# A change to a kernel

A Trainium2 kernel in Tile. Each change is traced through the code before it is run; then its result is given, and at the end why.

## The inputs

From the reference program:

~~~python
D_MODEL = 1024
BATCH = 1
SEQ = 512
DEPTH = 1
D_RNN = 1024
RNN_BLOCKS = 4
RNN_BW = D_RNN // RNN_BLOCKS
CONV_W = 4
LRU_C = 8.0
ATT_GROUPS = ((128, 1), (512, 4), (2048, 16))
N_GROUPS = len(ATT_GROUPS)
ATT_HEADS = 8
ATT_HEAD_DIM = 64
ATT_W = ATT_HEADS * ATT_HEAD_DIM
ATT_BLOCK = 128
OFF_XR = 0
OFF_YR = OFF_XR + D_RNN
OFF_Q = OFF_YR + D_RNN
OFF_K = OFF_Q + N_GROUPS * ATT_W
OFF_V = OFF_K + N_GROUPS * ATT_W
OFF_GA = OFF_V + N_GROUPS * ATT_W
OFF_GB = OFF_GA + D_MODEL
N_IN = OFF_GB + D_MODEL
N_EXPERTS = 32
TOP_K = 4
D_FF = D_MODEL
SWIGLU_ALPHA = 1.702
SWIGLU_LIMIT = 7.0
MOE_BLOCK = 128
PLE_DIM = 256
ALPHA = (2.0 * DEPTH) ** 0.25
BETA = (8.0 * DEPTH) ** -0.25
LN_EPS = 1e-5
kernel_name = 'hybrid_rglru_dilated_attn_moe_deepnorm'
_first_inputs = setup_inputs
_narrow_inputs = setup_inputs
~~~

The reference program's inputs, by name, type and shape:

~~~text
x: float32 [1, 512, 1024]
p: float32 [1, 1, 512, 256]
w_in: float32 [1, 1024, 8704]
conv_w: float32 [1, 4, 1024]
conv_b: float32 [1, 1024]
w_rg: float32 [1, 4, 256, 256]
b_rg: float32 [1, 1024]
w_ig: float32 [1, 4, 256, 256]
b_ig: float32 [1, 1024]
lru_lambda: float32 [1, 1024]
w_rnn_out: float32 [1, 1024, 1024]
w_att_out: float32 [1, 512, 1024]
w_out: float32 [1, 1024, 1024]
ln1_g: float32 [1, 1024]
ln1_b: float32 [1, 1024]
w_router: float32 [1, 1024, 32]
b_router: float32 [1, 32]
w_gate: float32 [1, 32, 1024, 1024]
b_gate: float32 [1, 32, 1024]
w_up: float32 [1, 32, 1024, 1024]
b_up: float32 [1, 32, 1024]
w_down: float32 [1, 32, 1024, 1024]
b_down: float32 [1, 32, 1024]
ln2_g: float32 [1, 1024]
ln2_b: float32 [1, 1024]
w_ple: float32 [1, 256, 1024]
w_ple_gate: float32 [1, 1024, 1024]
b_ple_gate: float32 [1, 1024]
ln3_g: float32 [1, 1024]
ln3_b: float32 [1, 1024]
~~~

## The kernel

This version passes the check below. Parts that the changes do not touch are left out, as marked.

~~~python
import math
from collections import deque
from contextlib import ExitStack
import concourse.bass as bass
import concourse.tile as tile
from concourse import mybir
from concourse.masks import make_identity
F32 = mybir.dt.float32
F32R = mybir.dt.float32r
BF16 = mybir.dt.bfloat16
I32 = mybir.dt.int32
U32 = mybir.dt.uint32
AF = mybir.ActivationFunctionType
OP = mybir.AluOpType
AX = mybir.AxisListType
PSUM = bass.MemoryType.PSUM
S = 512
D = 1024
KT = D // 128
R = 4
HEADS = 8
NG = 3
AW = 512
OFF_XR, OFF_YR, OFF_Q, OFF_K, OFF_V, OFF_GA, OFF_GB = 0, 1024, 2048, 3584, 5120, 6656, 7680
# ... lines 25 to 31 stand in the diff
class InOrder:
    def __init__(self, tc, engine):
        self.tc, self.engine, self.on = tc, engine, False
    def __getattr__(self, name):
        method = getattr(self.engine, name)
        def call(*args, **kw):
            ins = method(*args, **kw)
            return self.tc.keep_in_program_order(ins) if self.on else ins
        return call
class TwoBanks:
    def __init__(self, tiles):
        self.tiles = tiles
    def __getitem__(self, key):
        return self.tiles[key[1].start // 512]
def build(tc, a, out):
    nc = tc.nc
    V, A, T = [InOrder(tc, engine) for engine in (nc.vector, nc.scalar, nc.tensor)]
    G = nc.gpsimd
    w_in = a["w_in"][0]
    def hi_lo(hi, lo, src):
        A.activation(hi, src, AF.Copy)
        V.tensor_tensor(lo, src, hi.bitcast(F32), op=OP.subtract)
    def mm3(ps, lhs, rhs, first, last):
        T.matmul(ps, lhs[0], rhs[0], start=first, stop=False)
        T.matmul(ps, lhs[0], rhs[1], start=False, stop=False)
        T.matmul(ps, lhs[1], rhs[0], start=False, stop=last)
    stacks = []
    def stack():
        stacks.append(ExitStack())
        return stacks[-1]
    top = stack()
    const = top.enter_context(tc.tile_pool(name="const", bufs=1))
# ... lines 64 to 71 stand in the diff
    def w_load(parts, kt=KT):
        n = sum(p.shape[1] for p in parts)
        raw = wp.tile([128, kt, n], F32, name="wraw", bufs=2)
        c = 0
        for p in parts:
            m = p.shape[1]
            nc.sync.dma_start(raw[:, :, c:c + m], p.rearrange("(k p) n -> p k n", p=128))
            c += m
        return raw
    def w_split(raw, into=None):
        _, kt, n = raw.shape
        if into is None:
            into = [wp.tile([128, kt, n], F32R, name=name) for name in ("whi", "wlo")]
        hi, lo = into
        for k in range(0, kt, 4):
            c = slice(k, min(k + 4, kt))
            hi_lo(hi[:, c], lo[:, c], raw[:, c])
        return hi, lo
    def w_unit(parts, kt=KT, into=None):
        return w_split(w_load(parts, kt), into)
    def run_units(units):
        ws = [w_unit(*units[0][:2])]
        for n, (_, _, use) in enumerate(units):
            if n + 1 < len(units):
                ws.append(w_unit(*units[n + 1][:2]))
            use(ws[n])
    bgu = const.tile([128, D], F32R, name="bgu")
# ... lines 99 to 101 left out
    xth = xtp.tile([128, KT, S], F32R, name="xth")
    xtl = xtp.tile([128, KT, S], F32R, name="xtl")
    x_v = a["x"][0].rearrange("(r i) d -> i r d", r=R)
    out_v = out[0].rearrange("(r i) d -> i r d", r=R)
    def project(ps, w, m, ks=range(KT)):
        c = slice(m * 128, m * 128 + 128)
        for k in ks:
            mm3(ps, (w[0][:, k, c], w[1][:, k, c]), (xth[:, k], xtl[:, k]), k == 0, k == KT - 1)
# ... lines 110 to 115 left out
    ot = [o_tile(p) for p in range(4)]
    att = stack()
    ap_ = att.enter_context(tc.tile_pool(name="att", bufs=2))
    mk = att.enter_context(tc.tile_pool(name="mask", bufs=1))
    dr = att.enter_context(tc.tile_pool(name="attd", bufs=2, space=bass.MemoryType.DRAM))
    ps_p = att.enter_context(tc.tile_pool(name="psp", bufs=2, space=PSUM))
# ... lines 122 to 129 stand in the diff
        di = mt.tile([128, 256], I32, name="di")
        G.iota(di, pattern=[[-1, 256]], base=128, channel_multiplier=1)
        df = mt.tile([128, 256], F32, name="df")
        V.tensor_copy(df, di)
        d4 = mt.tile([128, 128], I32, name="d4")
        V.tensor_scalar(d4, di[:, 128:], 3, None, op0=OP.bitwise_and)
# ... lines 136 to 138 left out
        V.tensor_scalar(t0, df, 0.0, None, op0=OP.is_ge)
        V.tensor_scalar(mask12[:, 0], t0[:, 128:], 1.0, -NEG, op0=OP.subtract, op1=OP.mult)
        V.scalar_tensor_tensor(d4f, d4f, 0.0, t0[:, 128:], op0=OP.is_equal, op1=OP.mult)
        V.tensor_scalar(mask12[:, 1], d4f, 1.0, -NEG, op0=OP.subtract, op1=OP.mult)
        V.scalar_tensor_tensor(t0, df, 128.0, t0, op0=OP.is_le, op1=OP.mult)
        V.tensor_scalar(mask0, t0, 1.0, -NEG, op0=OP.subtract, op1=OP.mult)
# ... lines 145 to 148 left out
    def qkv_items(p, st):
        def cols(off, g, n=128):
            return w_in[:, off + g * AW + p * 128: off + g * AW + p * 128 + n]
        def to_q(g, ps):
            A.activation(st["q"][:, g], ps, AF.Copy)
        def to_k(g, ps):
            A.activation(st["k"][0:64, g, 0], ps[0:64], AF.Copy)
            V.tensor_copy(st["k"][64:128, g, 1], ps[64:128])
        def qk_item(n, ps=None):
            if n == 0:
                st["q"] = ap_.tile([128, NG, S], F32, name="q")
                st["k"] = ap_.tile([128, NG, 2, S], F32, name="k")
                G.memset(st["k"][64:128, :, 0], 0.0)
                G.memset(st["k"][0:64, :, 1], 0.0)
            todo = [(OFF_Q, 0, to_q), (OFF_Q, 1, to_q), (OFF_Q, 2, to_q),
                    (OFF_K, 0, to_k), (OFF_K, 1, to_k), (OFF_K, 2, to_k)]
            if ps is None:
# ... lines 166 to 168 left out
                project(ps, st["w"], n % (st["w"][0].shape[2] // 128))
            todo[n][2](todo[n][1], ps)
        def v_item(n, first):
            key = "v0" if first else "v12"
            if n == 0:
                st["w"] = w_unit([cols(OFF_V, 0, 256)] if first else [cols(OFF_V, 1), cols(OFF_V, 2)])
                st[key] = ap_.tile([128, R, 256], F32, name=key)
# ... lines 176 to 182 left out
        its = [lambda ps=None, n=n: qk_item(n, ps) for n in range(6)] + [lambda n=n: v_item(n, False) for n in (0, 2)]
# ... lines 184 to 195 left out
    def att_a(p, n, st):
# ... lines 197 to 200 left out
        lo = 0 if n else 128
# ... lines 202 to 211 left out
        for side, (s, mask, c) in enumerate(((s0, mask0, lo), (s12, mask12.rearrange("p a b -> p (a b)"), 0))):
# ... lines 213 to 217 left out
            for h in range(2):
                A.activation(m[:, h, c:], m[:, h, c:], AF.Exp, bias=nm[:, side, h:h + 1], scale=0.125,
                             accum_out=stat[:, side, n, 2 + h:3 + h])
# ... lines 221 to 230 left out
    def att_b(n, sm):
        pts = []
        for side in range(2):
            bs = range(2) if n or side else (1,)
            tp = ps_t.tile([128, 2, 2, 128], F32, name="pt")
# ... lines 236 to 238 left out
            pt = ap_.tile([128, 2, 2, 128], F32, name=f"pt{side}")
# ... lines 240 to 258 left out
    def att_d(p, st):
        own, other = st["st"], st["other"]
# ... lines 261 to 266 left out
        A.activation(e, e, AF.Exp, scale=0.125)
# ... lines 268 to 273 left out
        V.tensor_tensor(u, u, z[:, :, :, :, None].to_broadcast([128, 2, R, 2, 64]), op=OP.mult)
        oT = ps_o.tile([128, S], F32, name="oT")
        for side in range(2):
            for n in range(R):
                T.matmul(oT[:, (cls if side else blk)(n)], u[:, side, n].rearrange("p h d -> p (h d)"), ident,
                         start=side == 0 and n == 0, stop=side == 1 and n == R - 1)
        A.activation(ot[p], oT, AF.Copy)
    sts = [dict() for _ in range(4)]
    its = qkv_items(0, sts[0])
    for engine in (V, A, T):
        engine.on = True
    x4, raw = [], []
    for q in range(4):
        x4.append(gh_tile(q).rearrange("p a b -> p (a b)").rearrange("p (r c) -> p r c", r=R))
        nc.sync.dma_start(x4[q], x_v[:, :, q * 256:q * 256 + 256])
        if q == 0:
            raw.append(w_load([w_in[:, OFF_Q:OFF_Q + 128]]))
    raw.append(w_load([w_in[:, OFF_Q + AW:OFF_Q + AW + 128]]))
    for q in range(4):
        for kk in range(2):
            k = 2 * q + kk
            tp = ps_t.tile([128, S], F32, name="pt")
            for r in range(R):
                T.transpose(tp[:, r * 128:(r + 1) * 128], x4[q][:, r, kk * 128:kk * 128 + 128], ident)
            hi_lo(xth[:, k], xtl[:, k], tp)
        if q == 0:
            w = w_split(raw[0])
# ... lines 301 to 303 left out
    project(ps, w, 0, (KT - 2, KT - 1))
    gh = [gh_tile(n) for n in range(4)]
    sts[0]["w"] = w_split(raw[1])
    its[0](ps)
    for engine in (V, A, T):
        engine.on = False
    for it in its[1:]:
# ... lines 311 to 319 stand in the diff
            for _ in range(2):
                if fill:
                    fill.popleft()()
            if prev:
                att_c(*prev)
            pts = att_b(n, sm)
# ... lines 326 to 337 left out
    gates = [[mg_tile(j, c) for c in range(KT)] for j in range(2)]
    mgh, mgl = [None] * KT, [None] * KT
# ... lines 340 to 342 left out
    ghh = fp.tile([128, KT, S], F32R, name="ghh", bufs=1)
# ... lines 344 to 346 left out
    ps_g = mid_ps.enter_context(tc.tile_pool(name="psg", bufs=4, space=PSUM))
# ... lines 348 to 352 left out
    for n, name in enumerate(("conv_b", "b_rg", "b_ig", "lru_lambda")):
        nc.sync.dma_start(pr[32 + 8 * n:40 + 8 * n], a[name][0].rearrange("(c p) -> c p", p=128))
    tp = ps_g.tile([128, 64], F32, name="pg")
    T.transpose(tp, pr, ident[:64, :64])
    par = r1.tile([128, 8, 8], F32, name="par")
    V.tensor_copy(par.rearrange("p j c -> p (j c)"), tp)
# ... lines 359 to 391 left out
    def rnn_out(n, w):
# ... lines 393 to 396 left out
                ps = ps_g.tile([128, S], F32, name="pg")
# ... lines 398 to 400 left out
        V.tensor_tensor(g, g, xc[n], op=OP.mult)
# ... lines 402 to 404 left out
        A.activation(r, r, AF.Exp, scale=-2.0)
        A.activation(q, q, AF.Sqrt)
        V.scalar_tensor_tensor(q, r, 1.0, q, op0=OP.add, op1=OP.mult)
        V.tensor_tensor(q, q, g, op=OP.mult)
        for m in range(2):
            V.tensor_tensor_scan(q[:, m], r[:, m], q[:, m], 0.0, OP.mult, OP.add)
        V.tensor_tensor(q, gh[n], q, op=OP.mult)
        lo = gh_tile(n, F32R)
        hi_lo(ghh[:, 2 * n:2 * n + 2], lo, q)
        ghl.extend(lo[:, m] for m in range(2))
        if n == 0:
            for p in range(4):
                lo = (r if p < 2 else g)[:, p % 2]
# ... lines 418 to 459 left out
    def branch(w, u, src, g, after):
        kt = len(src[1])
        for m in range(2):
            c = slice(m * 128, m * 128 + 128)
            ps = ps_p.tile([128, S], F32, name="pp")
            for k in range(kt):
                mm3(ps, (w[0][:, k, c], w[1][:, k, c]), (src[0][:, k], src[1][k]), k == 0, k == kt - 1)
            V.tensor_tensor(g[2 * u + m], g[2 * u + m], ps, op=OP.mult)
            after(2 * u + m)
    def merge(c):
        g = fp.tile([128, S], F32, name="g")
        V.tensor_tensor(g, gates[0][c], gates[1][c], op=OP.add)
        mgh[c], mgl[c] = [mg_tile(j, c, F32R) for j in range(2)]
        hi_lo(mgh[c], mgl[c], g)
    units = []
    for u in range(4):
        units.append((cols(a["w_att_out"][0], u), 4, lambda w, u=u: branch(
            w, u, (oth, otl), gates[1], lambda c: None)))
    for u in range(4):
        units.append((cols(a["w_rnn_out"][0], u), KT, lambda w, u=u: branch(w, u, (ghh, ghl), gates[0], merge)))
# ... lines 480 to 484 left out
    ring = stack()
    w3 = ring.enter_context(tc.tile_pool(name="w3", bufs=1))
    wr_p = ring.enter_context(tc.tile_pool(name="ring", bufs=2))
    mo = stack()
    mp = mo.enter_context(tc.tile_pool(name="moe1", bufs=1))
    slots = {"wraw": (wp, 2), "ring": (wr_p, 4), "ringb": (wr_p, 2)}
    order = deque(["ring"] * 4 + ["ring2"] * 2 + ["wraw"] * 2 + ["ringb"] * 2)
    w_n = [0]
    def w_pair(shape):
        w_n[0] += 1
        pool = w3 if w_n[0] % 3 == 0 else wp
        return [pool.tile(shape, F32R, name=name) for name in ("whi", "wlo")]
    def slot(tag, shape, dt=F32):
        pool, m = slots[tag]
        return pool.tile(shape, dt, name=tag, tag=tag, bufs=m)
# ... lines 500 to 517 stand in the diff
    rt = x1_st.enter_context(tc.tile_pool(name="rt", bufs=2))
    acc = mp.tile([128, R, D], F32, name="acc")
    x1 = acc
    epst = mp.tile([128, 1], F32, name="epst")
    V.memset(epst, EPS)
    ps_r = ps_g
    def bcast(ap, shape):
        return ap.to_broadcast(shape)
    def row(src):
        return src.rearrange("(o d) -> o d", o=1)
    def norm(pool, x, st, g, b):
# ... lines 529 to 531 left out
        A.activation(rs, mv[:, 1:2], AF.Sqrt, bias=epst)
        V.scalar_tensor_tensor(x, x, mv[:, 0:1], g, op0=OP.subtract, op1=OP.mult)
        V.reciprocal(rs, rs)
        V.scalar_tensor_tensor(x, x, rs, b, op0=OP.mult, op1=OP.add)
    ln1 = x1p.tile([128, 2, D], F32, name="ln1")
    for j, name in enumerate(("ln1_g", "ln1_b")):
        nc.sync.dma_start(ln1[:, j], bcast(row(a[name][0]), [128, D]))
    for r in range(R):
        nc.sync.dma_start(x1[:, r], x_v[:, r])
    st1 = x1p.tile([128, R, 4, 6], F32, name="st1")
    wro = x1p.tile([128, KT, E], F32, name="wro")
    nc.sync.dma_start(wro, a["w_router"][0].rearrange("(p k) e -> p k e", k=KT))
    bro = x1p.tile([E, 1], F32, name="bro")
    nc.sync.dma_start(bro, a["b_router"][0].rearrange("(e o) -> e o", o=1))
    ie = x1p.tile([128, E], F32, name="ie")
# ... lines 547 to 567 stand in the diff
        xt1 = rt.tile([128, KT, 128], F32, name="xt1", bufs=1)
        xv = x1[:, r].rearrange("p (q k) -> p k q", k=KT)
        for j in range(2):
            tp = ps_r.tile([128, 4, 128], F32, name="pg")
            for k in range(4):
                T.transpose(tp[:, k], xv[:, 4 * j + k], ident)
            if j:
                V.tensor_copy(xt1[:, 4 * j:4 * j + 4], tp)
            else:
                A.activation(xt1[:, 4 * j:4 * j + 4], tp, AF.Copy)
        lp = ps_r.tile([E, 128], F32, name="pg")
        for k in range(KT):
            T.matmul(lp, wro[:, k], xt1[:, k], start=k == 0, stop=k == KT - 1)
        lT = rt.tile([E, 128], F32, name="lT")
        A.activation(lT, lp, AF.Identity, bias=bro)
        lq = ps_r.tile([128, E], F32, name="pg")
        T.transpose(lq, lT, ident[:E, :E])
        lg = rt.tile([128, E], F32, name="lg")
        V.tensor_copy(lg, lq)
        v8 = rt.tile([128, 8], F32, name="v8", bufs=R)
        i8 = rt.tile([128, 8], U32, name="i8")
        V.max(v8, lg)
        V.max_index(i8, v8, lg)
# ... lines 591 to 635 stand in the diff
        wo.append(w_unit(cols(a["w_out"][0], u), into=into))
    pw = w_unit([a["w_ple"][0]], kt=2, into=[slot("ringb", [128, 2, D], F32R) for _ in range(2)])
    p4 = slot("wraw", [128, R, PLE])
    nc.sync.dma_start(p4, a["p"][0, 0].rearrange("(r i) c -> i r c", r=R))
    pT = [x1p.tile([128, 2, S], F32R, name=f"pT{j}") for j in range(2)]
    for k in range(2):
        tp = ps_r.tile([128, S], F32, name="pg")
        for r in range(R):
            T.transpose(tp[:, r * 128:r * 128 + 128], p4[:, r, k * 128:k * 128 + 128], ident)
        hi_lo(pT[0][:, k], pT[1][:, k], tp)
    load_next(2)
    for r in range(R):
        t = slice(r * 128, r * 128 + 128)
        for u in range(4):
            c = slice(u * 256, u * 256 + 256)
            ps = ps_p.tile([128, 256], F32, name="pp")
            for k in range(KT):
                mm3(ps, (mgh[k][:, t], mgl[k][:, t]), (wo[u][0][:, k], wo[u][1][:, k]), k == 0, k == KT - 1)
            V.scalar_tensor_tensor(x1[:, r, c], x1[:, r, c], ALPHA, ps, op0=OP.mult, op1=OP.add)
            V.bn_stats(st1[:, r, u], x1[:, r, c])
        norm(x1p, x1[:, r], st1[:, r], ln1[:, 0], ln1[:, 1])
        A.dma_start(tab[t, 0:D], x1[:, r])
        if r:
            route(r - 1)
    mg_st.close()
# ... lines 661 to 682 stand in the diff
        T.transpose(tq, gd[:, r], ident)
        A.activation(gst[0:E, c], tq, AF.Copy)
        A.activation(gst[E:2 * E, c], tq, AF.Copy)
        V.tensor_tensor(gst[2 * E:3 * E, c], tq, gst[0:E, c].bitcast(F32), op=OP.subtract)
    pv = w_pair([128, 4, 512])
    for r in range(R):
        c = slice(r * 128, r * 128 + 128)
        for j in range(2):
# ... lines 691 to 694 left out
            A.activation(pv[j][:, r].bitcast(F32), ps, AF.Copy)
            nc.sync.dma_start(pled[c, h], pv[j][:, r].bitcast(F32))
    load_next(2)
    x1_st.close()
    mid_ps.close()
    wk_st = stack()
    mw = wk_st.enter_context(tc.tile_pool(name="mw", bufs=2))
    ps_g = wk_st.enter_context(tc.tile_pool(name="psg", bufs=1, space=PSUM))
    ps_u = wk_st.enter_context(tc.tile_pool(name="psu", bufs=1, space=PSUM))
# ... lines 704 to 709 stand in the diff
        v = src.rearrange("p (q k) -> p k q", k=KT)
        tp = ps_t.tile([128, KT, 128], F32, name="pt")
        for k in range(KT):
            T.transpose(tp[:, k], v[:, k], ident)
        for j in range(2):
            c = slice(4 * j, 4 * j + 4)
            if whole:
                A.activation(into[0][:, c], tp[:, c], AF.Copy)
# ... lines 718 to 758 stand in the diff
                load_next(1)
            if between:
                between(q)
    C7 = 7.0 / (1.0 + math.exp(-1.702 * 7.0))
# ... lines 763 to 782 stand in the diff
            A.activation(yh[:, h], ps[:, h], AF.Copy, scale=wt)
            V.scalar_tensor_tensor(yl[:, h], ps[:, h], wt, yh[:, h].bitcast(F32), op0=OP.mult, op1=OP.subtract)
        return yh, yl, put
    def down_mm(e, between=None):
        if e == E - 1:
            ps = ps_g.tile([128, D], F32, name="pg")
        else:
# ... lines 790 to 821 stand in the diff
            if e + 2 < E:
# ... lines 823 to 866 stand in the diff
                    times(ps, lhs, (-1, k))
                    if bias:
                        br = mw.tile([128, D], F32, name="yh", bufs=1)
                        nc.sync.dma_start(br, a[bias][0, de].to_broadcast([128, D]))
                        V.tensor_tensor(br, br, ps, op=OP.add)
                    if k == "g":
                        A.activation(h, br, AF.Gelu_apprx_sigmoid)
                    elif k == "u":
                        V.tensor_scalar(br, br, 7.0, -7.0, op0=OP.min, op1=OP.max)
                        V.tensor_scalar(br, br, 1.0, None, op0=OP.add)
                        V.scalar_tensor_tensor(h, h, C7, br, op0=OP.min, op1=OP.mult)
# ... lines 878 to 884 stand in the diff
    gather(1)
    index(2)
    gate_mm(0)
# ... lines 888 to 897 stand in the diff
    wg = []
    wgv = a["w_ple_gate"][0].rearrange("(p k) n -> p k n", k=KT)
    loads += [(E - 1, "d", q) for q in range(4)]
    for u in range(4):
        t = slot("ring2", WG) if u < 2 else w3.tile(WG, F32, name=("whi", "wlo")[u - 2])
        nc.sync.dma_start(t, wgv[:, :, u * 256:u * 256 + 256])
        wg.append(t)
        if u % 2:
            load_next(2)
    def ln_rows(names, tag):
        t = slot(tag, [128, 2, D])
        for j, name in enumerate(names):
            nc.sync.dma_start(t[:, j], bcast(row(a[name][0]), [128, D]))
        return t[:, 0], t[:, 1]
    def rows_of(src, tag):
        got = []
        for r in range(R):
            if r % 2 == 0:
                t = slot(tag, [128, 2, D])
# ... lines 917 to 923 stand in the diff
    lns.append(ln_rows(("ln3_g", "ln3_b"), "ring"))
    scratch = slot("ring", [128, 2, D])
    def wg_split(u):
        if u < 2:
            pair = [wp.tile(WG, F32R, name=name) for name in ("whi", "wlo")]
        elif u == 2:
            pair = [slot("ring2", WG, F32R) for _ in range(2)]
        else:
            pair = [w3.tile(WG, F32R, name="whi"), wg_lo]
        hi_lo(*pair, wg[u])
        wg[u] = pair
    def in_down(q):
# ... lines 936 to 952 stand in the diff
                bias_rows(sums[q][:, h], q, h)
# ... lines 954 to 963 stand in the diff
    st3 = mp.tile([128, 4, 6], F32, name="st3")
    def place_last(r):
        if r == 2:
            sums.append(ps_g.tile([128, D], F32, name="pg"))
        elif r == 3:
            sums.append(TwoBanks([ps_y.tile([128, 512], F32, name="py") for _ in HS]))
        for h in HS:
# ... lines 971 to 973 left out
            place(ps, E - 1, r, h, False, True)
    def mean(r, n):
        nm = rest[:, n, r, 0:1]
        V.tensor_tensor(nm, part[:, n, r, 0:1], part[:, n, r, 1:2], op=OP.add)
        V.tensor_scalar(nm, nm, -1.0 / D, None, op0=OP.mult)
    def add_sums(r):
        for j, h in enumerate(HS):
            V.tensor_tensor_reduce(acc[:, r, h], acc[:, r, h], sums[r][:, h], 1.0, 0.0, OP.add, OP.add,
                                   part[:, 0, r, j:j + 1])
        mean(r, 0)
    def norm_a(r, n):
        nm, sq, rs = [rest[:, n, r, j:j + 1] for j in range(3)]
        A.activation(scratch[:, 0], acc[:, r], AF.Square, bias=nm, accum_out=sq)
        V.scalar_tensor_tensor(scratch[:, 1], acc[:, r], nm, lns[n][0], op0=OP.add, op1=OP.mult)
    def norm_b(r, n):
        sq, rs = [rest[:, n, r, j:j + 1] for j in (1, 2)]
        A.activation(rs, sq, AF.Sqrt, scale=1.0 / D, bias=epst)
        V.reciprocal(rs, rs)
        V.scalar_tensor_tensor(acc[:, r], scratch[:, 1], rs, lns[n][1], op0=OP.mult, op1=OP.add)
    def columns(r, u, ps, x):
        hi, lo = wg[u]
        T.matmul(ps, selb[96:128], bdn[96:128, u * 256:u * 256 + 256], start=True, stop=False)
        for k in range(KT):
            mm3(ps, (x[0][:, k], x[1][:, k]), (hi[:, k], lo[:, k]), False, k == KT - 1)
    def embed(r, ps, c, g, **kw):
        A.activation(g[:, c], ps, AF.Sigmoid)
        V.tensor_tensor(g[:, c], g[:, c], plev[r][:, c], op=OP.mult)
        V.scalar_tensor_tensor(acc[:, r, c], acc[:, r, c], ALPHA, g[:, c], op0=OP.mult, op1=OP.add, **kw)
    def embed_block(r):
        g = mw.tile([128, D], F32, name="sg", bufs=1)
# ... lines 1004 to 1018 left out
    for r in range(R - 1):
        pss.append((ps_g if r % 2 else ps_u).tile([128, D], F32, name="pg" if r % 2 else "pu"))
# ... lines 1021 to 1037 left out
    ps4 = [ps_g.tile([128, D], F32, name="pg"), ps_t.tile([128, D], F32, name="pt")]
    ps4 = [ps[:, 0:256] for ps in ps4 + [ps_y.tile([128, 512], F32, name="py") for _ in range(2)]]
# ... lines 1040 to 1046 left out
            g = mw.tile([128, D], F32, name="sg", bufs=1)
# ... lines 1048 to 1077 left out
~~~

## The check

Each version is built for the chip and then run in the instruction-level simulator with its race detector on. The run must end, and the outputs must be finite and agree with the reference within bounds. A version can fail by a data race, a semaphore race, a deadlock, NaN or inf, wrong values, a read of memory that it has not written, or a refusal by the build. The simulator fills memory that was never written with NaN and refuses most reads of bytes that still belong to an earlier tile. Tile gives a tile its slot at its first write; tiles of one tag take their slots in the order in which the code first writes them, while other ready work may be reordered; a deadlock over slots is found when the kernel is built.

## Change 1, to the kernel above

~~~diff
--- before.py
+++ after.py
@@ -25,7 +25,7 @@
 E = 32
 TOP = 4
 PLE = 256
-TAB = D + E
+SM = 64
 ALPHA = 2.0 ** 0.25
 EPS = 1e-5
 NEG = -1e30
@@ -64,8 +64,9 @@
     ident = const.tile([128, 128], F32, name="ident")
     make_identity(nc, ident)
     dram = top.enter_context(tc.tile_pool(name="dram", bufs=1, space=bass.MemoryType.DRAM))
-    tab = dram.tile([S, TAB], F32, name="tab")
-    ybuf = dram.tile([S + 128, D], F32, name="ybuf")
+    tab = dram.tile([S, D], F32, name="tab")
+    gtab = dram.tile([S, E], F32, name="gtab")
+    yall = dram.tile([E * 128, D], F32, name="yall")
     pled = dram.tile([S, D], F32, name="pled")
     phase1 = stack()
     wp = phase1.enter_context(tc.tile_pool(name="w", bufs=2))
@@ -122,8 +123,6 @@
     ps_s = att.enter_context(tc.tile_pool(name="pss", bufs=2, space=PSUM))
     ps_t = att.enter_context(tc.tile_pool(name="pst", bufs=2, space=PSUM))
     ps_o = att.enter_context(tc.tile_pool(name="pso", bufs=1, space=PSUM))
-    zero = mk.tile([128, 256], F32, name="zero")
-    G.memset(zero, 0.0)
     mask0 = mk.tile([128, 256], F32, name="mask0")
     mask12 = mk.tile([128, 2, 128], F32, name="mask12")
     with tc.tile_pool(name="mtmp", bufs=1) as mt:
@@ -311,9 +310,6 @@
         it()
     prev = None
     for p in range(4):
-        if p == 1:
-            tc.keep_in_program_order(A.dma_start(ybuf.rearrange("(p a) (b d) -> p (a b) d", p=128, d=256),
-                                                 zero[:, None, :].to_broadcast([128, (S + 128) // 32, 256])))
         fill = deque(qkv_items(p + 1, sts[p + 1]) if p + 1 < 4 else gate_items())
         for n in range(R):
             sm = att_a(p, n, sts[p])
@@ -500,18 +496,24 @@
     def next_slot(shape):
         order.rotate(-1)
         return slot(order[-1], shape)
-    mats = {}
+    mats, regs = {}, {}
     srcs = {"g": a["w_gate"][0], "u": a["w_up"][0], "d": a["w_down"][0]}
     loads = deque([(0, "g"), (0, "u")])
     for e in range(E):
         loads += [(e + 1, "g"), (e, "d"), (e + 1, "u")] if e < E - 2 else []
     loads += [(E - 1, "g"), (E - 1, "u"), (E - 2, "d")]
     loads = deque((e, k, q) for e, k in loads for q in range(4))
+    perm = mp.tile([1, E], I32, name="perm")
     def load_next(n=4):
         for _ in range(min(n, len(loads))):
             e, k, q = loads.popleft()
             t = next_slot([128, 2, D])
-            nc.sync.dma_start(t, srcs[k][e].rearrange("(p k) f -> p k f", k=KT)[:, 2 * q:2 * q + 2])
+            if e and e not in regs:
+                regs[e] = nc.values_load(perm[0:1, e:e + 1], engines=[mybir.EngineType.SP], min_val=0, max_val=E - 1,
+                                         skip_runtime_bounds_check_because="a permutation of the experts")
+            src = srcs[k][bass.ds(regs[e], 1)].rearrange("o (p k) f -> p (o k) f", k=KT) if e else \
+                srcs[k][0].rearrange("(p k) f -> p k f", k=KT)
+            nc.sync.dma_start(t, src[:, 2 * q:2 * q + 2])
             mats[e, k, q] = t
     x1_st = stack()
     x1p = x1_st.enter_context(tc.tile_pool(name="x1", bufs=1))
@@ -547,21 +549,38 @@
     G.iota(ie, pattern=[[1, E]], base=0, channel_multiplier=0, allow_small_or_imprecise_dtypes=True)
     ip = mp.tile([128, 1], F32, name="ip")
     G.iota(ip, pattern=[[0, 1]], base=0, channel_multiplier=1, allow_small_or_imprecise_dtypes=True)
-    iS = mp.tile([128, S], F32, name="iS")
-    G.iota(iS, pattern=[[1, S]], base=0, channel_multiplier=0, allow_small_or_imprecise_dtypes=True)
-    eyeS = mp.tile([128, E], F32R, name="eyeS")
-    for j in range(2):
-        V.tensor_tensor(eyeS[64 * j:64 * j + 64], ident[64 * j:64 * j + 64, 64 * j:64 * j + E],
-                        ident[64 * j:64 * j + 64, 64 * j + E:64 * j + 2 * E], op=OP.add)
+    ip2 = mp.tile([128, 1], F32, name="ip2")
+    V.tensor_scalar(ip2, ip, 63.5, -64.0, op0=OP.is_gt, op1=OP.mult)
+    V.tensor_tensor(ip2, ip2, ip, op=OP.add)
+    two = mp.tile([128, SM], F32, name="two")
+    V.tensor_tensor(two, ident[:, 0:SM], ident[:, SM:128], op=OP.add)
+    first = mp.tile([128, 1], F32R, name="first")
+    V.memset(first.bitcast(F32), 0.0)
+    V.memset(first.bitcast(F32)[0:1], 1.0)
+    pick = mp.tile([128, E], F32R, name="pick")
+    V.memset(pick.bitcast(F32), 0.0)
+    pickb = {k: mp.tile([128, E], F32R, name="pick_" + k) for k in "gu"}
+    for t in pickb.values():
+        V.memset(t.bitcast(F32), 0.0)
+    half = x1p.tile([E, E // 2, 2], F32, name="half")
+    V.memset(half[:, :, 0], 1.0)
+    V.memset(half[:, :, 1], 0.5)
     selb = mp.tile([128, 128], F32R, name="selb")
     V.memset(selb.bitcast(F32)[96:128], 0.0)
     V.memset(selb.bitcast(F32)[96:98], 1.0)
     mT = x1p.tile([E, S], F32, name="mT")
-    one = x1p.tile([E, S], F32, name="one")
+    one = x1p.tile([E, 1], F32, name="one")
     V.memset(one, 1.0)
+    eidx = x1p.tile([E, 1], F32, name="eidx")
+    V.tensor_scalar(eidx, ip[0:E], 0.25, None, op0=OP.add)
+    own = x1p.tile([E, 1], F32, name="own")
+    V.scalar_tensor_tensor(own, ident[0:E, 0:1], -1e5, ip[0:E], op0=OP.mult, op1=OP.add)
     gst = mp.tile([96, S], F32R, name="gst")
-    cum = mp.tile([E, S], F32R, name="cum")
+    cum = mp.tile([128, S], F32R, name="cum")
+    V.memset(cum.bitcast(F32), 0.0)
     gd = x1p.tile([128, R, E], F32, name="gd")
+    ohs = mp.tile([128, R, TOP, E], F32, name="ohs")
+    evs = mp.tile([128, R, TOP], F32, name="evs")
     picks = []
     def route(r):
         c = slice(r * 128, r * 128 + 128)
@@ -591,45 +610,56 @@
         idf = rt.tile([128, TOP], F32, name="idf")
         V.tensor_copy(idf, i8[:, :TOP])
         sh = [128, TOP, E]
-        oh = rt.tile(sh, F32, name="oh", bufs=R)
+        oh = ohs[:, r]
         V.tensor_tensor(oh, bcast(ie[:, None, :], sh), bcast(idf[:, :, None], sh), op=OP.is_equal)
         mm = rt.tile([128, E], F32, name="mm")
         V.tensor_reduce(mm, oh.rearrange("p k e -> p e k"), axis=AX.X, op=OP.add)
         tq = ps_r.tile([E, 128], F32, name="pg")
         T.transpose(tq, mm, ident)
         V.tensor_copy(mT[:, c], tq)
-        picks.append((v8, oh))
+        picks.append(v8)
     def weigh(r):
-        v8, oh = picks[r]
+        v8, oh, ev = picks[r], rt.tile([128, TOP, E], F32, name="oh"), evs[:, r]
         sh = [128, TOP, E]
         nv = rt.tile([128, 1], F32, name="nv")
         V.tensor_scalar(nv, v8[:, 0:1], -1.0, None, op0=OP.mult)
-        ev = rt.tile([128, TOP], F32, name="ev")
         es = rt.tile([128, 1], F32, name="es")
         A.activation(ev, v8[:, :TOP], AF.Exp, bias=nv, accum_out=es)
         V.reciprocal(es, es)
         V.tensor_scalar(ev, ev, es, None, op0=OP.mult)
-        V.tensor_tensor(oh, oh, bcast(ev[:, :, None], sh), op=OP.mult)
+        V.tensor_tensor(oh, ohs[:, r], bcast(ev[:, :, None], sh), op=OP.mult)
         V.tensor_reduce(gd[:, r], oh.rearrange("p k e -> p e k"), axis=AX.X, op=OP.add)
-        A.dma_start(tab[r * 128:r * 128 + 128, D:], gd[:, r])
+        A.dma_start(gtab[r * 128:r * 128 + 128], gd[:, r])
+    def small(e):
+        return e % 2 == 1
     def on_chip(e):
-        return e % 2 == 1 or e >= E - 2
+        return e >= E - 2
     sel = {}
     def index(e, cb=None, junk=None):
         if cb is None:
             cb = ps_y.tile([128, S], F32, name="py")
-            junk = mw.tile([128, S], F32, name="u1", bufs=1)
-        T.matmul(cb, bcast(eyeS[0:E, e:e + 1], [E, 128]), cum, start=True, stop=True)
+            junk = cb
+        T.matmul(cb, bcast(pick[:, e:e + 1] if e else first, [128, 128]), cum, start=True, stop=True)
         pos = mp.tile([128, 1], F32, name="pos", bufs=5)
-        V.tensor_scalar(junk, cb, ip, None, op0=OP.is_le, op1=OP.add, accum_out=pos)
+        V.tensor_scalar(junk, cb, ip2 if small(e) else ip, None, op0=OP.is_le, op1=OP.add, accum_out=pos)
         idx = mp.tile([128, 1], I32, name="idx", bufs=3)
         V.tensor_copy(idx, pos)
         sel[e] = [pos, idx]
+    def fetch(into, src, idx, n=128):
+        G.indirect_dma_start(out=into[:n], out_offset=None, in_=src,
+                             in_offset=bass.IndirectOffsetOnAxis(ap=idx[:n], axis=0),
+                             bounds_check=src.shape[0] - 1, oob_is_err=False)
     def gather(e):
         idx = sel[e][1]
-        G.indirect_dma_start(out=xg, out_offset=None, in_=tab,
-                             in_offset=bass.IndirectOffsetOnAxis(ap=idx[:, :1], axis=0),
-                             bounds_check=S - 1, oob_is_err=False)
+        if small(e):
+            fetch(xgs, tab, idx, SM)
+        else:
+            fetch(xg, tab, idx)
+        if on_chip(e):
+            wtg = mp.tile([128, E], F32, name="wtg", bufs=2)
+            G.memset(wtg, 0.0)
+            fetch(wtg, gtab, idx)
+            sel[e].append(wtg)
     wo = []
     for u in range(4):
         into = w_pair([128, KT, 256]) if u < 3 else [slot("ring", [128, KT, 256], F32R) for _ in range(2)]
@@ -661,22 +691,80 @@
     mr_st = stack()
     mr = mr_st.enter_context(tc.tile_pool(name="mr", bufs=2, side="right"))
     slots["ring2"] = (mr, 2)
-    xg = mr.tile([128, TAB], F32, name="xg", bufs=1)
+    xg = mr.tile([128, D], F32, name="xg", bufs=1)
     G.memset(xg, 0.0)
+    xgs = mr.tile([128, D], F32, name="xgs", bufs=1)
+    G.memset(xgs, 0.0)
     load_next(6)
     for r in range(R - 1):
         weigh(r)
     route(R - 1)
     weigh(R - 1)
-    V.tensor_tensor_scan(cum, one, mT, 0.0, OP.mult, OP.add)
+    V.tensor_tensor_scan(cum[0:E], bcast(one, [E, S]), mT, 0.0, OP.mult, OP.add)
     index(0, ps_r.tile([128, S], F32, name="pg"), rt.tile([128, S], F32, name="xt1", bufs=1))
     gather(0)
+    def col(name):
+        return x1p.tile([E, 1], F32, name=name)
+    n_e = cum.bitcast(F32)[0:E, S - 1:S]
+    key, keyq, rank, pos_e, t16, cap = [col(n) for n in ("key", "keyq", "rank", "pos_e", "t16", "cap")]
+    ones = x1p.tile([E, 128], F32, name="ones")
+    V.memset(ones, 1.0)
+    V.tensor_scalar(key, n_e, 32.0, own, op0=OP.mult, op1=OP.subtract)
+    V.tensor_scalar(keyq, key, 0.25, None, op0=OP.add)
+    def across(v, n):
+        dg = x1p.tile([E, E], F32, name="dg", bufs=2)
+        V.tensor_scalar(dg, ident[:E, :E], v, None, op0=OP.mult)
+        ps = ps_r.tile([n, E], F32, name="pg")
+        T.matmul(ps, ones[:, 0:n], dg, start=True, stop=True)
+        return ps
+    jk = x1p.tile([E, E], F32, name="jk")
+    V.tensor_scalar(jk, across(key, E), keyq, None, op0=OP.is_gt, op1=OP.add, accum_out=rank)
+    V.tensor_scalar(t16, rank, E / 2 - 0.5, None, op0=OP.is_gt)
+    V.tensor_scalar(pos_e, t16, float(1 - E), None, op0=OP.mult)
+    V.scalar_tensor_tensor(pos_e, rank, 2.0, pos_e, op0=OP.mult, op1=OP.add)
+    V.tensor_scalar(cap, t16, float(SM - 128), 128.0, op0=OP.mult, op1=OP.add)
+    V.tensor_scalar(pick[0:E], ie[0:E], pos_e, None, op0=OP.is_equal)
+    pk = pick.bitcast(F32)[0:E]
     tq = ps_r.tile([1, E], F32, name="pg")
-    T.transpose(tq, cum[:, S - 1:S].bitcast(F32), ident[:E, :E])
+    T.matmul(tq, eidx, pk, start=True, stop=True)
+    V.tensor_copy(perm, tq)
+    hv = half.rearrange("e a b -> e (a b)")
+    V.tensor_tensor(pickb["g"][0:E], pk, hv, op=OP.mult)
+    for k, p in (("g", E), ("u", 2 * E), ("u", 3 * E)):
+        V.tensor_copy(pickb[k][p:p + E], pickb["g"].bitcast(F32)[0:E])
+    V.tensor_tensor(t16, n_e, cap, op=OP.subtract)
+    tq = ps_r.tile([1, E], F32, name="pg")
+    T.transpose(tq, t16, ident[:E, :E])
     big = mp.tile([1, 1], F32, name="big")
     V.tensor_reduce(big, tq, axis=AX.X, op=OP.max)
+    V.tensor_scalar(big, big, 0.0, None, op0=OP.max)
     bigi = mp.tile([1, 1], I32, name="bigi")
     V.tensor_copy(bigi, big)
+    capd = dram.tile([E, 1], F32, name="capd")
+    G.dma_start(capd, cap)
+    rows = mp.tile([128, 3, E], F32, name="rows")
+    V.tensor_copy(rows[:, 0], across(pos_e, 128))
+    V.tensor_copy(rows[:, 2], across(cap, 128))
+    V.tensor_scalar(rows[:, 1], rows[:, 0], 128.0, -1.0, op0=OP.mult, op1=OP.add)
+    cT = x1p.tile([128, R, E], F32, name="cT")
+    for r in range(R):
+        tq = ps_r.tile([128, E], F32, name="pg")
+        T.transpose(tq, cum.bitcast(F32)[0:E, r * 128:r * 128 + 128], ident[:E, :E])
+        V.tensor_copy(cT[:, r], tq)
+    sh = [128, R, E]
+    far = x1p.tile(sh, F32, name="far")
+    V.tensor_tensor(far, cT, bcast(rows[:, 2:3], sh), op=OP.is_gt)
+    V.scalar_tensor_tensor(cT, far, 8192.0, cT, op0=OP.mult, op1=OP.add)
+    V.tensor_tensor(cT, cT, bcast(rows[:, 1:2], sh), op=OP.add)
+    yrow = x1p.tile([128, R * TOP], F32, name="yrow")
+    for r in range(R):
+        where = rt.tile([128, TOP, E], F32, name="oh")
+        V.tensor_tensor(where, ohs[:, r], bcast(cT[:, r:r + 1], [128, TOP, E]), op=OP.mult)
+        V.tensor_reduce(yrow[:, r * TOP:r * TOP + TOP], where, axis=AX.X, op=OP.add)
+    ev = evs.rearrange("p r k -> p (r k)")
+    V.scalar_tensor_tensor(ev, yrow, float((E - 2) * 128) - 0.5, ev, op0=OP.is_lt, op1=OP.mult)
+    yidx = mp.tile([128, R * TOP], I32, name="yidx")
+    V.tensor_copy(yidx, yrow)
     for r in range(R):
         c = slice(r * 128, r * 128 + 128)
         tq = ps_r.tile([E, 128], F32, name="pg")
@@ -704,6 +792,8 @@
     ps_y = wk_st.enter_context(tc.tile_pool(name="psy", bufs=2, space=PSUM))
     ps_t = wk_st.enter_context(tc.tile_pool(name="pst", bufs=1, space=PSUM))
     HS = [slice(0, 512), slice(512, 1024)]
+    iS = mw.tile([128, S], F32, name="iS", bufs=1)
+    G.iota(iS, pattern=[[1, S]], base=0, channel_multiplier=0, allow_small_or_imprecise_dtypes=True)
     def turn(name, src, n, whole=False):
         pool = mw if n else mr
         into = [pool.tile([128, KT, 128], F32 if whole else F32R, name=name + p, bufs=1) for p in ("h" if whole else "hl")]
@@ -718,41 +808,57 @@
             else:
                 hi_lo(into[0][:, c], into[1][:, c], tp[:, c])
         return into
+    def halves(name, src):
+        t = mw.tile([128, KT, 128], F32R, name=name + "h", bufs=1)
+        hi_lo(t[:, :, 0:SM], t[:, :, SM:], src)
+        return [t]
     def take(e):
-        wt = mw.tile([128, 1], F32, name="wt")
-        V.tensor_copy(wt, xg[:, D + e:D + e + 1])
-        sel[e][1] = wt
-        if not on_chip(e):
-            pos = sel[e][0]
-            far = mw.tile([128, 1], F32, name="far")
-            V.tensor_scalar(far, pos, float(S), ip, op0=OP.is_ge, op1=OP.mult)
-            sidx = mw.tile([128, 1], I32, name="sidx")
-            V.tensor_tensor(sidx, pos, far, op=OP.add)
-            sel[e].append(sidx)
-        xT[e] = turn("x", xg[:, :D], e % 2)
+        if on_chip(e):
+            wt = mw.tile([128, 1], F32, name="wt")
+            junk = mw.tile([128, E], F32, name="oh", bufs=1)
+            V.scalar_tensor_tensor(junk, rows[:, 0], float(e), sel[e][2], op0=OP.is_equal, op1=OP.mult, accum_out=wt)
+            sel[e][1] = wt
+        if small(e):
+            tp = ps_t.tile([128, KT, 128], F32, name="pt")
+            v = xgs.rearrange("p (q k) -> p k q", k=KT)
+            for k in range(KT):
+                T.transpose(tp[:, k], v[:, k], ident)
+            xT[e] = halves("x", tp[:, :, 0:SM])
+        else:
+            xT[e] = turn("x", xg, 0)
+    def fold(ps):
+        s = mw.tile([128, KT, 128], F32, name="gs", bufs=1)
+        for j, h in enumerate(HS):
+            A.activation(s[:, :, j * 64:j * 64 + 64], ps[:, h].rearrange("p (q k) -> p k q", k=KT), AF.Copy)
+        def to_psum():
+            tp = ps_t.tile([128, KT, SM], F32, name="pt")
+            for k in range(KT):
+                T.matmul(tp[:, k], s[:, k], two, start=True, stop=True)
+            return tp
+        return to_psum
     def times(ps, lhs, key, bias=None, between=None):
         e = key[0]
+        whole = lhs[0].dtype == F32 or key == (E - 1, "d")
         if bias is not None:
             for h in HS:
-                T.matmul(ps[:, h], bcast(eyeS[bias:bias + 64, e:e + 1], [64, 128]), bgu[bias:bias + 64, h],
-                         start=True, stop=False)
+                T.matmul(ps[:, h], bcast(pickb[bias][:, e:e + 1], [128, 128]), bgu[:, h], start=True, stop=False)
         for q in range(4):
             raw = mats.pop((*key, q))
-            if len(lhs) > 1:
+            if not whole:
                 hi, lo = w_pair([128, 2, D])
                 if e >= 0:
                     hi_lo(hi, lo, raw)
                 else:
                     for kk, part in enumerate(raw):
                         hi_lo(hi[:, kk], lo[:, kk], part)
-                terms = ((0, hi), (0, lo), (1, hi))
+                terms = ((lhs[0], hi), (lhs[0], lo)) + tuple((x, hi) for x in lhs[1:])
             else:
-                terms = ((0, raw),)
+                terms = ((lhs[0].bitcast(F32), raw),)
             for kk in range(2):
                 k = 2 * q + kk
                 for n, (x, w) in enumerate(terms):
                     for h in HS:
-                        T.matmul(ps[:, h], lhs[x][:, k], w[:, kk, h],
+                        T.matmul(ps[:, h], x[:, k], w[:, kk, h],
                                  start=bias is None and k == 0 and n == 0,
                                  stop=k == KT - 1 and n == len(terms) - 1)
             if e >= 0:
@@ -763,20 +869,37 @@
     xT, sg, hT, ys = {}, {}, {}, {}
     def gate_mm(e, between=None):
         ps = ps_g.tile([128, D], F32, name="pg")
-        times(ps, xT[e], (e, "g"), 0, between)
+        times(ps, xT[e], (e, "g"), "g", between)
+        if small(e):
+            sg[e] = fold(ps)
+            return
         sg[e] = mw.tile([128, D], F32, name="sg", bufs=1)
         for h in HS:
             A.activation(sg[e][:, h], ps[:, h], AF.Gelu_apprx_sigmoid)
+    def gelu(e):
+        tp = sg[e]()
+        sg[e] = mw.tile([128, KT, SM], F32, name="sg", bufs=1)
+        A.activation(sg[e], tp, AF.Gelu_apprx_sigmoid)
     def up_mm(e, between):
         ps = ps_u.tile([128, D], F32, name="pu")
-        times(ps, xT.pop(e), (e, "u"), 64, between)
+        times(ps, xT.pop(e), (e, "u"), "u", between)
+        if small(e):
+            return fold(ps)
         s = sg.pop(e)
         for h in HS:
             V.tensor_scalar(ps[:, h], ps[:, h], 8.0, -6.0, op0=OP.min, op1=OP.max)
         for h in HS:
             V.scalar_tensor_tensor(s[:, h], s[:, h], C7, ps[:, h], op0=OP.min, op1=OP.mult)
         return s
-    def finish(ps, pos, wt, names=("yh", "yl", "put")):
+    def hidden(e, up):
+        if small(e):
+            tp, s = up(), sg.pop(e)
+            V.tensor_scalar(tp, tp, 8.0, -6.0, op0=OP.min, op1=OP.max)
+            V.scalar_tensor_tensor(s, s, C7, tp, op0=OP.min, op1=OP.mult)
+            hT[e] = halves("h", s)
+        else:
+            hT[e] = turn("h", up, 1, e == E - 2)
+    def finish(ps, pos, wt, names=("yh", "gs", "xh")):
         yh, yl, put = [mw.tile([128, n], F32R, name=name, bufs=1) for name, n in zip(names, (D, D, S))]
         V.tensor_scalar(put, iS, pos, None, op0=OP.is_equal)
         for h in HS:
@@ -790,32 +913,34 @@
             ps = TwoBanks([ps_y.tile([128, 512], F32, name="py") for _ in range(2)])
         times(ps, hT.pop(e), (e, "d"), None, between)
         if e == E - 2:
-            ys[e] = finish(ps, *sel.pop(e), ("hh", "hl", "u1"))
-        elif on_chip(e):
-            ys[e] = finish(ps, *sel.pop(e))
+            ys[e] = finish(ps, *sel.pop(e)[:2], ("hh", "hl", "sg"))
+        elif e == E - 1:
+            ys[e] = finish(ps, *sel.pop(e)[:2])
+        elif small(e):
+            y, low = [mw.tile([SM, D], F32, name=name, bufs=1) for name in ("yh", "gs")]
+            for h in HS:
+                A.activation(low[:, h], ps[:, h][SM:], AF.Copy)
+                V.tensor_tensor(y[:, h], ps[:, h][:SM], low[:, h], op=OP.add)
+            G.dma_start(yall[e * 128:e * 128 + SM], y)
         else:
-            pos, wt, sidx = sel.pop(e)
             y = mw.tile([128, D], F32, name="yh", bufs=1)
             for h in HS:
-                A.activation(y[:, h], ps[:, h], AF.Copy, scale=wt)
-            G.indirect_dma_start(out=ybuf, out_offset=bass.IndirectOffsetOnAxis(ap=sidx[:, :1], axis=0),
-                                 in_=y, in_offset=None, bounds_check=S + 127, oob_is_err=True,
-                                 compute_op=OP.add)
+                A.activation(y[:, h], ps[:, h], AF.Copy)
+            G.dma_start(yall[e * 128:e * 128 + 128], y)
     def place(ps, e, r, h, first, last):
         yh, yl, put = ys[e]
         c = slice(r * 128, r * 128 + 128)
         T.matmul(ps, put[:, c], yh[:, h], start=first, stop=False)
         T.matmul(ps, put[:, c], yl[:, h], start=False, stop=last)
-    def combine(e, r):
-        for h in HS:
-            ps = ps_y.tile([128, 512], F32, name="py")
-            place(ps, e, r, h, True, True)
-            if e == 1:
-                V.scalar_tensor_tensor(acc[:, r, h], acc[:, r, h], ALPHA, ps, op0=OP.mult, op1=OP.add)
-            elif e < 0:
-                V.scalar_tensor_tensor(acc[:, r, h], ps, 1.0 / ALPHA, acc[:, r, h], op0=OP.mult, op1=OP.add)
-            else:
-                V.tensor_tensor(acc[:, r, h], acc[:, r, h], ps, op=OP.add)
+    got = {}
+    def bring(r, k):
+        n = r * TOP + k
+        if n % 2 == 0:
+            got[n // 2] = slot(("ringb", "ring")[n // 2 % 2], [128, 2, D])
+        fetch(got[n // 2][:, n % 2], yall, yidx[:, n:n + 1])
+    def add(r, k):
+        n = r * TOP + k
+        V.scalar_tensor_tensor(acc[:, r], got[n // 2][:, n % 2], evs[:, r, k:k + 1], acc[:, r], op0=OP.mult, op1=OP.add)
     def in_up(e, q):
         if q == 2 and e + 1 < E:
             take(e + 1)
@@ -823,44 +948,59 @@
                 gather(e + 2)
         if q == 3 and e + 3 < E:
             index(e + 3)
+        if e == E - 2:
+            for n in (2 * q, 2 * q + 1):
+                bring(n // TOP, n % TOP)
     def in_gate(e, q, up):
-        if e - 1 in ys:
-            combine(e - 1, q)
-        if q == 2:
-            hT[e] = turn("h", up, 1, e == E - 2)
+        if e == 1:
+            V.tensor_scalar(acc[:, q], acc[:, q], ALPHA, None, op0=OP.mult)
+        if q == (1 if small(e) else 2):
+            hidden(e, up)
+        if e == E - 2:
+            add(0, q)
+            bring(2, q)
+    def in_down_mm(e, q):
+        if q == 1 and small(e + 1):
+            gelu(e + 1)
+    def in_last_up(q):
+        add(1, q)
+        bring(3, q)
     index(1)
     most = nc.values_load(bigi[0:1, 0:1], min_val=0, max_val=S,
                           skip_runtime_bounds_check_because="a count of tokens")
-    with tc.If(most > 128):
+    with tc.If(most > 0):
         cumd = dram.tile([E, S], F32, name="cumd")
         eyed = dram.tile([E, E], F32, name="eyed")
-        nc.sync.dma_start(cumd, cum.bitcast(F32))
+        nc.sync.dma_start(cumd, cum.bitcast(F32)[0:E])
         nc.sync.dma_start(eyed, ident[0:E, 0:E])
-        sl = mw.tile([128, 1], F32, name="sl", bufs=1)
-        for b in range(1, S // 128):
-            V.tensor_scalar(sl, ip, float(b * 128), None, op0=OP.add)
+        sl, sl0 = [mw.tile([128, 1], F32, name=name, bufs=1) for name in ("sl", "sl0")]
+        for b in range((S - SM) // 128 + 1):
+            V.tensor_scalar(sl0, ip, float(b * 128), None, op0=OP.add)
             with tc.For_i(0, E, 1) as e:
                 de = bass.ds(e, 1)
-                cb = mw.tile([128, S], F32, name="u1", bufs=1)
+                cb = mw.tile([128, S], F32, name="hl", bufs=1)
                 nc.sync.dma_start(cb, cumd[de].to_broadcast([128, S]))
+                nc.sync.dma_start(sl, capd[de].to_broadcast([128, 1]))
+                V.tensor_tensor(sl, sl, sl0, op=OP.add)
                 pos = mw.tile([128, 1], F32, name="gpos", bufs=1)
                 V.tensor_scalar(cb, cb, sl, None, op0=OP.is_le, op1=OP.add, accum_out=pos)
                 idx = mw.tile([128, 1], I32, name="gidx", bufs=1)
                 V.tensor_copy(idx, pos)
-                G.indirect_dma_start(out=xg, out_offset=None, in_=tab,
-                                     in_offset=bass.IndirectOffsetOnAxis(ap=idx[:, :1], axis=0),
-                                     bounds_check=S - 1, oob_is_err=False)
+                fetch(xg, tab, idx)
+                wtg = mw.tile([128, E], F32, name="gwtg", bufs=1)
+                V.memset(wtg, 0.0)
+                fetch(wtg, gtab, idx)
                 oh = mw.tile([128, E], F32, name="oh", bufs=1)
                 nc.sync.dma_start(oh, eyed[de].to_broadcast([128, E]))
                 wt = mw.tile([128, 1], F32, name="gwt", bufs=1)
-                V.tensor_tensor(oh, oh, xg[:, D:], op=OP.mult)
+                V.tensor_tensor(oh, oh, wtg, op=OP.mult)
                 V.tensor_reduce(wt, oh, axis=AX.X, op=OP.add)
-                lhs = turn("x", xg[:, :D], 1)
+                lhs = turn("x", xg, 0)
                 h = mw.tile([128, D], F32, name="sg", bufs=1)
                 for k, bias in (("g", "b_gate"), ("u", "b_up"), ("d", None)):
                     src = srcs[k][de].rearrange("o (p k) f -> p (o k) f", k=KT)
                     for q in range(4):
-                        mats[-1, k, q] = [mr.tile([128, D], F32, name=name, bufs=1) for name in ("xh", "xl")]
+                        mats[-1, k, q] = [mw.tile([128, D], F32, name=name, bufs=1) for name in ("xh", "gs")]
                         for kk, t in enumerate(mats[-1, k, q]):
                             G.dma_start(t, src[:, 2 * q + kk])
                     ps = {"g": ps_g, "u": ps_u, "d": ps_g}[k].tile([128, D], F32, name={"g": "pg", "u": "pu", "d": "pg"}[k])
@@ -878,7 +1018,10 @@
                         lhs = turn("h", h, 1)
                 ys[-1] = finish(ps, pos, wt)
                 for r in range(R):
-                    combine(-1, r)
+                    for c in HS:
+                        ps = ps_y.tile([128, 512], F32, name="py")
+                        place(ps, -1, r, c, True, True)
+                        V.scalar_tensor_tensor(acc[:, r, c], ps, 1.0 / ALPHA, acc[:, r, c], op0=OP.mult, op1=OP.add)
         del ys[-1]
         gather(0)
     take(0)
@@ -888,10 +1031,10 @@
     for e in range(E - 1):
         up = up_mm(e, lambda q: in_up(e, q))
         gate_mm(e + 1, lambda q: in_gate(e, q, up))
-        ys.pop(e - 1, None)
         if e < E - 2:
-            down_mm(e)
-    up = up_mm(E - 1, lambda q: None)
+            down_mm(e, lambda q: in_down_mm(e, q))
+    gelu(E - 1)
+    up = up_mm(E - 1, in_last_up)
     for engine in (V, A, T):
         engine.on = True
     WG = [128, KT, 256]
@@ -917,7 +1060,6 @@
             nc.sync.dma_start(t[:, r % 2], src[r * 128:r * 128 + 128])
             got.append(t[:, r % 2])
         return got
-    yb = rows_of(ybuf, "ringb")
     lns = [ln_rows(("ln2_g", "ln2_b"), "wraw")]
     wg_lo = slot("wraw", WG, F32R)
     plev = rows_of(pled, "ring")
@@ -936,17 +1078,16 @@
         if q == 0:
             wg_split(0)
         if q == 1:
-            hT[E - 1] = turn("x", up, 0, True)
+            hidden(E - 1, up)
         if q == 2:
             wg_split(1)
+        add(2, q)
     down_mm(E - 2, in_down)
     sums = [ps_u.tile([128, D], F32, name="pu"), TwoBanks([ps_y.tile([128, 512], F32, name="py") for _ in HS])]
     def bias_rows(ps, r, h):
         T.matmul(ps, gst[:, r * 128:r * 128 + 128], bdn[0:96, h], start=True, stop=False)
         place(ps, E - 2, r, h, False, False)
     tiny = mp.tile([128, 1], F32, name="tiny")
-    def add_rows(r):
-        V.tensor_tensor(acc[:, r], acc[:, r], yb[r], op=OP.add)
     def in_last(q):
         if q < 2:
             for h in HS:
@@ -954,10 +1095,7 @@
             wg_split(q + 2)
         elif q == 2:
             A.activation(tiny, epst, AF.Sqrt)
-            add_rows(0)
-        else:
-            for r in range(1, R):
-                add_rows(r)
+        add(3, q)
     down_mm(E - 1, in_last)
     part = mp.tile([128, 2, R, 2], F32, name="part")
     rest = mp.tile([128, 2, R, 3], F32, name="rest")
~~~

### Trace

1. Hunks in order.
 - `TAB` goes and `SM = 64` comes.
 - DRAM `tab` [512,1024], `gtab` [512,32] and `yall` [4096,1024] replace `tab` with weights and `ybuf`.
 - The `zero` tile and the DMA that zeroed `ybuf` go.
 - `load_next` indexes experts through `perm` and SP registers.
 - New constants: `ip2`, `two`, `first`, `pick`, `pickb`, `half`; `cum` has 128 partitions.
 - `ohs` and `evs` persist in `mp`.
 - `index`, `fetch` and `gather` gain a 64-slot form; `xgs` is added.
 - New ranking code writes `pos_e`, `cap`, `perm`, `rows`, `yrow`, `yidx`.
 - Small experts run through `halves`, `fold`, `gelu`, `hidden`.
 - `down_mm` stores into `yall`; `bring` and `add` gather from it into tags `ring` and `ringb`.
 - The overflow `If` uses `capd`.
 - The tail calls `add(2, q)` and `add(3, q)`.

2. Is `perm` written before `load_next` reads it? The deque begins with (0,g) and (0,u), 8 quarters. `load_next(2)` and `load_next(6)` consume exactly those, and e = 0 takes no register. The next call, `load_next(2)` after the `pled` loop, meets (1,"g",0). It follows `V.tensor_copy(perm, tq)`, so the dependency is recorded.

3. Is the ranking a permutation? `own` is -1e5 for expert 0, so its key is 32n + 1e5 and its rank 0. Others have 32n - e, all distinct, and `keyq` adds 0.25 so a key never beats itself. Rank 0 gives position 0, rank 15 gives 30, rank 16 gives 32 - 31 = 1, rank 31 gives 31. `cap` is 128 for ranks 0 to 15 and 64 for the rest. Position parity matches `small(e)`. `eidx` = e + 0.25 gives an integer for `perm` after conversion under truncation or nearest. This closes.

4. Are the new matmul operands fully written? `pick` and both `pickb` tiles are zeroed on 128 partitions, then filled at 0, 32, 64, 96. `cum` is zeroed on 128, then the scan writes 0:32. `first` is zeroed and row 0 set to 1. Contractions over 128 therefore meet zeros. The rows of `bgu` are filled in left-out lines; the old code already read 0:64 and 64:128, all of them.

5. Does a small expert add up? Columns 0:64 of `xh` are the high part and 64:128 the low part. Both see `hi` and `lo` of the weight. `fold` transposes via `two`, whose entry is 1 at rows j and j + 64, so the halves are summed. The bias is 0.5 in each half through `half`, giving 1. `fold` puts feature d = 8q + k into column q of each k, matching the `(p k)` weight layout. For down, `low` comes from partitions 64:128 by ScalarE and is added to 0:64; the VectorE add has one PSUM input and one SBUF input. This is right.

6. `index` now writes its comparison back onto `cb` in PSUM as fp32. VectorE may write 4-byte elements there, and `pos` comes from the accumulator. `idx` beyond 511 is skipped by `bounds_check`, with `xg`, `xgs` and `wtg` zeroed at first. No issue.

7. Which rows of `yall` are written? In `down_mm`, `e == E - 2` and `e == E - 1` go to `finish` and write nothing to DRAM. Small e writes `yall[e * 128:e * 128 + SM]`; large e writes 128 rows. For e = 0: rows 0 to 127. For e = 1: 128 to 191. For e = 29: 3712 to 3775. Rows 3840 to 4095 have no writer, and the removed zeroing DMA belonged to `ybuf`, with no counterpart for `yall`.

8. Which rows are read? `rows[:,1]` = 128·pos - 1, so `yrow` = 128·pos + cum - 1. A token routed to the expert at position 30, its first one, has cum 1 and `yrow` = 3840. At position 31 it is 3968. `yidx` is copied from `yrow` with no change for these. `fetch(..., yall, yidx[:, n:n + 1])` uses `bounds_check=src.shape[0] - 1` = 4095. Index 3840 is within bounds, so the row is fetched and not skipped.

9. Can such tokens be absent? There are 512·4 = 2048 routings over 32 experts, mean 64. Position 30 holds the sixteenth expert in rank (with expert 0 put first). For it to be empty, the 15 ahead of it must take all 2048, and each expert can take at most 512; ordinary routing gives it dozens of tokens. So unwritten rows are fetched on every schedule.

10. Does the weight mask save it? `evs` is multiplied by `yrow < 3839.5`, hence is 0 for those entries. `add` then forms `got * ev + acc`. Memory never written holds NaN, and NaN times 0 is NaN. The mask protects only against finite contents. `bring` already meets this for block 0 while e = 30 runs.

11. Overflow rows: `far` adds 8192, past 4095, so their rows of `got` are left unwritten in a reused `ring` or `ringb` slot, while `add` reads all 128 partitions. Where a count exceeds its cap this is a read of stale bytes. It depends on the counts, unlike step 10.

12. Could the slots of `bring` deadlock? `got[4]` on `ringb` waits for `got[2]`, whose readers are `add(1,0)` and `add(1,1)`. Those need data already fetched and nothing behind the waiting Pool gather. No cycle shows in the printed lines.

13. Ordering on `yall`: `down_mm(29)` is issued in trip e = 29, before the first `bring` in trip 30, and Tile tracks the DRAM tile through its semaphores. The fault is the content, not the order.

14. Weighing: steps 7 to 10 are certain for any ordinary routing; step 11 is conditional. The expected first sign is NaN arriving through the fetched `yall` rows; the same fault could be reported as a read of never-written memory, but a DRAM source filled with NaN points to the former.

Verdict before the run: it produces NaN or inf (chance of passing: 9 in 100).

### Result

The version deadlocked.

~~~text
DeadlockException: Deadlock detected!
Tile hh_15024 (needed by I-15028, InstActivation from kernel.py::38) is waiting for a slot of tag 'hh' (without tag= or offset=, a tile's tag is its name) of pool 'mw' (bufs=1); all of that tag's slots are held by hh_15006.
Tile ring_14970 (needed by I-14971, InstDMACopy from kernel.py::1060) is waiting for a slot of tag 'ring' (without tag= or offset=, a tile's tag is its name) of pool 'ring' (bufs=4); all of that tag's slots are held by ring_14927, ring_14956, ring_14962, ring_14964.
If the tiles on a line above must be live at the same time, raise bufs= for their tag or give some of them another tag.
  line 1212, in kernel: with tile.TileContext(nc) as tc:
~~~

## Trying a fix

`hh_15006` is the tile of `halves("h", s)` for expert 31, made by `hidden(E - 1, up)` inside `down_mm(E - 2)`; `hh_15024` is `yh` of `finish` with the names `("hh", "hl", "sg")`. Expert 31 releases its tile only in `down_mm(E - 1)`, where `in_last` places `ys[E - 2]` before quarters 2 and 3. TensorE is in program order, so each waits for the other. `ring_14970`, the first tile of `plev`, waits behind that cycle. The change set it off by replacing `turn("x", up, 0, True)`, which used `mr`. Expert 31 needs storage apart from `hh`; `xh` in `mr` is free after `up_mm(30)`. Steps 7 to 11 name another fault: `yidx` addresses rows absent from `yall`. The zero-weight entries are pointed at row 0.

~~~diff
--- before.py
+++ after.py
@@ -764,4 +764,5 @@
     ev = evs.rearrange("p r k -> p (r k)")
     V.scalar_tensor_tensor(ev, yrow, float((E - 2) * 128) - 0.5, ev, op0=OP.is_lt, op1=OP.mult)
+    V.scalar_tensor_tensor(yrow, yrow, float((E - 2) * 128) - 0.5, yrow, op0=OP.is_lt, op1=OP.mult)
     yidx = mp.tile([128, R * TOP], I32, name="yidx")
     V.tensor_copy(yidx, yrow)
@@ -809,6 +810,6 @@
                 hi_lo(into[0][:, c], into[1][:, c], tp[:, c])
         return into
-    def halves(name, src):
-        t = mw.tile([128, KT, 128], F32R, name=name + "h", bufs=1)
+    def halves(name, src, pool=mw):
+        t = pool.tile([128, KT, 128], F32R, name=name + "h", bufs=1)
         hi_lo(t[:, :, 0:SM], t[:, :, SM:], src)
         return [t]
@@ -897,5 +898,5 @@
             V.tensor_scalar(tp, tp, 8.0, -6.0, op0=OP.min, op1=OP.max)
             V.scalar_tensor_tensor(s, s, C7, tp, op0=OP.min, op1=OP.mult)
-            hT[e] = halves("h", s)
+            hT[e] = halves("x", s, mr) if e == E - 1 else halves("h", s)
         else:
             hT[e] = turn("h", up, 1, e == E - 2)
~~~

With expert 31 in `mr`, `hh` is free once expert 30's last down matmul ends, so `finish` proceeds and the ring slots drain. The `xh` tile there has the same size, so no space is added. Row 0 of `yall` is always written and finite, so a weight of zero cancels it. The remaining risk lies in `sg` and `xh` of `mw`, held through `place_last` while left-out tail lines likely want them, and in the overflow path. Chance of passing: 70 in 100.

The patched version passed the check.

The build now completes and the check passes; the patched version was not run on a chip. Moving expert 31's tile to `mr` cures the cycle; the deadlock did not test the hunk on `yrow`, so that hunk is not proven. For steps 7 to 10, "rows absent from `yall`" is wrong: rows 3840 to 4095 exist but are unwritten. Only overflow skips are given up. Another tag for `finish`'s first tile was another place for a fix; it was not tried.

## Why change 1 failed

The deciding rule, from the message and the code: one slot cannot serve two tiles whose lives overlap. With `bufs=1`, the later tile's first write waits for the earlier tile's last reader, so that reader must not stand behind one of the later tile. Before the change, `turn("x", up, 0, True)` put the last expert's hidden rows in another pool, so the two lives shared no slot.

On a chip. The build stops while the instructions are being ordered, so no program exists and nothing reaches a chip.

The trace in hindsight. No step visited the tail's `hh` tiles. Step 12 asked about slots only for `bring` ("No cycle shows in the printed lines"), and step 5 checked the arithmetic of `halves` but not its tag or lifetime. The changed line `hidden(E - 1, up)` beside the removed `turn("x", up, 0, True)` was the place to look.

Steps 7 to 10 describe a separate fault, NaN from unwritten `yall` rows. It is consistent with the code but was not shown by a run: the build stopped first, and the patched version already sends those entries to row 0. The same line covers the skipped rows of step 11. Step 14's expected first sign, NaN, and the verdict were false: no run began, because the build's slot allocation, which step 14 had not cleared, stopped first.

To carry over. When a change moves a tile to another tag or pool, list every tile of that tag in write order. Check that the last reader of the tile that must give up a slot does not stand, by engine order or through its data, behind a use of the tile that takes the slot; with `bufs=1` these are neighbours in the list.
